# Splitting the second PLE-gate weight load in two and reordering the Vector sums that depend on it

A Trainium2 kernel in raw Bass, reviewed for correctness before it was run.

## The reference

~~~python
import jax, jax.numpy as jnp
from jax import lax
import numpy as np
D_MODEL = 1024
BATCH = 1
SEQ = 512
DEPTH = 1
DEC_BATCH = 8
DEC_SEQ = 8
PAST_LEN = 4096
PAGE_SIZE = 128
RET_H = 4
RET_DK = 64
RET_DV = 128
DN_H = 4
DN_DK = 128
DN_DV = 128
CONV_W = 4
CHUNK = 64
ROPE_BASE = 10000.0
N_GROUPS = 4
EXPERTS_PER_GROUP = 4
N_EXPERTS = N_GROUPS * EXPERTS_PER_GROUP
TOP_K = 2
D_EXPERT = 256
PLE_DIM = 256
EPS = 1e-6
RET_QK = RET_H * RET_DK
RET_VW = RET_H * RET_DV
DN_QK = DN_H * DN_DK
DN_VW = DN_H * DN_DV
DN_CONV_CH = 2 * DN_QK + DN_VW
IN_WIDTHS = (RET_QK, RET_QK, RET_VW, RET_VW, DN_CONV_CH, DN_VW, DN_H, DN_H, D_MODEL, D_MODEL)
IN_COLS = sum(IN_WIDTHS)
kernel_name = "hybrid_retention_gdn_hmoe_step"
def _split_points():
    pts, acc = [], 0
    for w in IN_WIDTHS[:-1]:
        acc += w
        pts.append(acc)
    return pts
def rmsnorm(x, g):
    xf = x.astype(jnp.float32)
    y = xf * lax.rsqrt(jnp.mean(xf * xf, axis=-1, keepdims=True) + EPS)
    return (y * g.astype(jnp.float32)).astype(x.dtype)
def rms_plain(xf):
    return xf * lax.rsqrt(jnp.mean(xf * xf, axis=-1, keepdims=True) + EPS)
def l2norm(xf):
    return xf * lax.rsqrt(jnp.sum(xf * xf, axis=-1, keepdims=True) + EPS)
def rotary(x, pos):
    half = x.shape[-1] // 2
    inv = 1.0 / (ROPE_BASE ** (jnp.arange(half, dtype=jnp.float32) / half))
    ang = pos.astype(jnp.float32)[:, None] * inv[None, :]
    cos, sin = jnp.cos(ang), jnp.sin(ang)
    x1, x2 = x[..., :half], x[..., half:]
    return jnp.concatenate([x1 * cos - x2 * sin, x1 * sin + x2 * cos], axis=-1)
def chunk_len(L):
    return CHUNK if L % CHUNK == 0 else L
def to_chunks(x, c):
    B, H, L = x.shape[:3]
    x = x.reshape((B, H, L // c, c) + x.shape[3:])
    return jnp.moveaxis(x, 2, 0)
def from_chunks(x):
    x = jnp.moveaxis(x, 0, 2)
    return x.reshape((x.shape[0], x.shape[1], -1) + x.shape[4:])
def retention(q, k, v, log_gamma, s0):
    c = chunk_len(q.shape[2])
    idx = jnp.arange(c, dtype=jnp.float32)
    diff = idx[:, None] - idx[None, :]
    causal = diff >= 0
    lg = log_gamma[:, None, None]
    decay = jnp.where(causal, jnp.exp(jnp.where(causal, diff, 0.0) * lg), 0.0)
    q_dec = jnp.exp((idx + 1.0)[None, :] * log_gamma[:, None])
    k_dec = jnp.exp((c - 1.0 - idx)[None, :] * log_gamma[:, None])
    chunk_dec = jnp.exp(c * log_gamma)
    def step(s, inp):
        qc, kc, vc = inp
        scores = jnp.einsum('bhid,bhjd->bhij', qc, kc) * decay
        o = (jnp.einsum('bhij,bhjv->bhiv', scores, vc)
             + jnp.einsum('bhid,bhdv->bhiv', qc * q_dec[..., None], s))
        s = s * chunk_dec[:, None, None] + jnp.einsum('bhjd,bhjv->bhdv', kc * k_dec[..., None], vc)
        return s, o
    s, o = lax.scan(step, s0, (to_chunks(q, c), to_chunks(k, c), to_chunks(v, c)))
    return from_chunks(o), s
def gated_delta(q, k, v, g, beta, s0):
    c = chunk_len(q.shape[2])
    dv = v.shape[-1]
    incl = jnp.tril(jnp.ones((c, c), dtype=bool))
    strict = jnp.tril(jnp.ones((c, c), dtype=bool), k=-1)
    eye = jnp.eye(c, dtype=jnp.float32)
    def step(s, inp):
        qc, kc, vc, gc, bc = inp
        G = jnp.cumsum(gc, axis=-1)
        diff = G[..., :, None] - G[..., None, :]
        dec = jnp.where(incl, jnp.exp(jnp.where(incl, diff, 0.0)), 0.0)
        kk = jnp.einsum('bhid,bhjd->bhij', kc, kc)
        a_mat = jnp.where(strict, kk * dec * bc[..., :, None], 0.0)
        eG = jnp.exp(G)[..., None]
        rhs = jnp.concatenate([bc[..., None] * vc, bc[..., None] * eG * kc], axis=-1)
        sol = lax.linalg.triangular_solve(eye + a_mat, rhs, left_side=True, lower=True,
                                          unit_diagonal=True)
        u_mat, w_mat = sol[..., :dv], sol[..., dv:]
        delta = u_mat - jnp.einsum('bhid,bhdv->bhiv', w_mat, s)
        qk = jnp.einsum('bhid,bhjd->bhij', qc, kc) * dec
        o = (jnp.einsum('bhid,bhdv->bhiv', qc * eG, s)
             + jnp.einsum('bhij,bhjv->bhiv', qk, delta))
        g_last = G[..., -1:]
        s = (s * jnp.exp(g_last)[..., None]
             + jnp.einsum('bhjd,bhjv->bhdv', kc * jnp.exp(g_last - G)[..., None], delta))
        return s, o
    s, o = lax.scan(step, s0, (to_chunks(q, c), to_chunks(k, c), to_chunks(v, c),
                               to_chunks(g, c), to_chunks(beta, c)))
    return from_chunks(o), s
def hybrid_layer(h, p_l, s_ret, s_dn, s_conv, positions,
                 norm_mix, w_in, conv_w, dn_a_log, dn_dt_bias, dn_norm,
                 w_ret_up, w_dn_up, w_out,
                 norm_ffn, w_router_group, b_router_group, w_router_expert, b_router_expert,
                 w_gate_up, w_down, norm_ple, w_ple_gate, w_ple_proj):
    B, L, _ = h.shape
    dt = h.dtype
    f32 = jnp.float32
    def heads(t, n):
        return t.reshape(B, L, n, -1).transpose(0, 2, 1, 3).astype(f32)
    u = rmsnorm(h, norm_mix)
    proj = jnp.einsum('bld,de->ble', u, w_in)
    rq, rk, rv, rg, dqkv, dz, da, db, gate_a, gate_b = jnp.split(proj, _split_points(), axis=-1)
    q = rotary(heads(rq, RET_H), positions) * (RET_DK ** -0.5)
    k = rotary(heads(rk, RET_H), positions)
    v = heads(rv, RET_H)
    log_gamma = jnp.log(1.0 - 2.0 ** (-5.0 - jnp.arange(RET_H, dtype=f32)))
    o_r, s_ret_new = retention(q, k, v, log_gamma, s_ret.astype(f32))
    o_r = rms_plain(o_r).transpose(0, 2, 1, 3).reshape(B, L, RET_VW)
    o_r = o_r * jax.nn.silu(rg.astype(f32))
    branch_a = jnp.einsum('blv,vd->bld', o_r.astype(dt), w_ret_up)
    xpad = jnp.concatenate([s_conv.astype(dt), dqkv], axis=1)
    conv = xpad[:, 0:L] * conv_w[0]
    for j in range(1, CONV_W):
        conv = conv + xpad[:, j:j + L] * conv_w[j]
    conv = jax.nn.silu(conv.astype(f32))
    conv_new = xpad[:, L:]
    cq, ck, cv = jnp.split(conv, [DN_QK, 2 * DN_QK], axis=-1)
    qd = l2norm(heads(cq, DN_H)) * (DN_DK ** -0.5)
    kd = l2norm(heads(ck, DN_H))
    vd = heads(cv, DN_H)
    g = -jnp.exp(dn_a_log.astype(f32)) * jax.nn.softplus(da.astype(f32) + dn_dt_bias.astype(f32))
    beta = jax.nn.sigmoid(db.astype(f32))
    o_d, s_dn_new = gated_delta(qd, kd, vd, g.transpose(0, 2, 1), beta.transpose(0, 2, 1),
                                s_dn.astype(f32))
    o_d = rms_plain(o_d) * dn_norm.astype(f32)
    o_d = o_d.transpose(0, 2, 1, 3).reshape(B, L, DN_VW) * jax.nn.silu(dz.astype(f32))
    branch_b = jnp.einsum('blv,vd->bld', o_d.astype(dt), w_dn_up)
    merged = jax.nn.sigmoid(gate_a) * branch_a + jax.nn.sigmoid(gate_b) * branch_b
    h = h + jnp.einsum('bld,de->ble', merged, w_out)
    u = rmsnorm(h, norm_ffn)
    grp_logits = (jnp.einsum('bld,dg->blg', u, w_router_group) + b_router_group).astype(f32)
    grp_prob = jax.nn.softmax(grp_logits, axis=-1)
    grp = jnp.argmax(grp_logits, axis=-1)
    p_grp = jnp.take_along_axis(grp_prob, grp[..., None], axis=-1)
    exp_logits = (jnp.einsum('bld,de->ble', u, w_router_expert) + b_router_expert).astype(f32)
    exp_logits = exp_logits.reshape(B, L, N_GROUPS, EXPERTS_PER_GROUP)
    in_grp = jnp.take_along_axis(exp_logits, grp[..., None, None], axis=2)[..., 0, :]
    top_v, top_i = lax.top_k(in_grp, TOP_K)
    w_top = jax.nn.softmax(top_v, axis=-1) * p_grp
    expert_id = grp[..., None] * EXPERTS_PER_GROUP + top_i
    combine = jnp.sum(jax.nn.one_hot(expert_id, N_EXPERTS, dtype=f32) * w_top[..., None], axis=-2)
    combine = combine.astype(dt)
    moe = jnp.zeros_like(h)
    for e in range(N_EXPERTS):
        gu = jnp.einsum('bld,df->blf', u, w_gate_up[e])
        hid = jax.nn.silu(gu[..., :D_EXPERT]) * gu[..., D_EXPERT:]
        moe = moe + combine[..., e:e + 1] * jnp.einsum('blf,fd->bld', hid, w_down[e])
    h = h + moe
    u = rmsnorm(h, norm_ple)
    gate = jax.nn.sigmoid(jnp.einsum('bld,de->ble', u, w_ple_gate))
    h = h + gate * jnp.einsum('blp,pd->bld', p_l, w_ple_proj)
    return h, s_ret_new, s_dn_new, conv_new
def setup_inputs(seed: int = 0) -> dict:
    key = jax.random.key(seed)
    ks = jax.random.split(key, 32)
    f32 = jnp.float32
    def nrm(k, shape, scale):
        return jax.random.normal(k, shape, f32) * scale
    def gain(k, shape):
        return 1.0 + 0.05 * jax.random.normal(k, shape, f32)
    dt_init = jax.random.uniform(ks[11], (DEPTH, DN_H), f32, 0.001, 0.1)
    return {
        "x_prompt": nrm(ks[0], (BATCH, SEQ, D_MODEL), 1.0),
        "x_sample": nrm(ks[1], (DEC_BATCH, DEC_SEQ, D_MODEL), 1.0),
        "p_prompt": nrm(ks[2], (DEPTH, BATCH, SEQ, PLE_DIM), 1.0),
        "p_sample": nrm(ks[3], (DEPTH, DEC_BATCH, DEC_SEQ, PLE_DIM), 1.0),
        "state_ret": nrm(ks[4], (DEPTH, DEC_BATCH, RET_H, RET_DK, RET_DV), 0.5),
        "state_dn": nrm(ks[5], (DEPTH, DEC_BATCH, DN_H, DN_DK, DN_DV), 0.1),
        "state_conv": nrm(ks[6], (DEPTH, DEC_BATCH, CONV_W - 1, DN_CONV_CH), 0.5),
        "norm_mix": gain(ks[7], (DEPTH, D_MODEL)),
        "w_in": nrm(ks[8], (DEPTH, D_MODEL, IN_COLS), D_MODEL ** -0.5),
        "conv_w": nrm(ks[9], (DEPTH, CONV_W, DN_CONV_CH), CONV_W ** -0.5),
        "dn_a_log": jnp.log(jax.random.uniform(ks[10], (DEPTH, DN_H), f32, 1.0, 16.0)),
        "dn_dt_bias": jnp.log(jnp.expm1(dt_init)),
        "dn_norm": gain(ks[12], (DEPTH, DN_DV)),
        "w_ret_up": nrm(ks[13], (DEPTH, RET_VW, D_MODEL), RET_VW ** -0.5),
        "w_dn_up": nrm(ks[14], (DEPTH, DN_VW, D_MODEL), DN_VW ** -0.5),
        "w_out": nrm(ks[15], (DEPTH, D_MODEL, D_MODEL), D_MODEL ** -0.5),
        "norm_ffn": gain(ks[16], (DEPTH, D_MODEL)),
        "w_router_group": nrm(ks[17], (DEPTH, D_MODEL, N_GROUPS), D_MODEL ** -0.5),
        "b_router_group": nrm(ks[18], (DEPTH, N_GROUPS), 0.01),
        "w_router_expert": nrm(ks[19], (DEPTH, D_MODEL, N_EXPERTS), D_MODEL ** -0.5),
        "b_router_expert": nrm(ks[20], (DEPTH, N_EXPERTS), 0.01),
        "w_gate_up": nrm(ks[21], (DEPTH, N_EXPERTS, D_MODEL, 2 * D_EXPERT), D_MODEL ** -0.5),
        "w_down": nrm(ks[22], (DEPTH, N_EXPERTS, D_EXPERT, D_MODEL), D_EXPERT ** -0.5),
        "norm_ple": gain(ks[23], (DEPTH, D_MODEL)),
        "w_ple_gate": nrm(ks[24], (DEPTH, D_MODEL, D_MODEL), D_MODEL ** -0.5),
        "w_ple_proj": nrm(ks[25], (DEPTH, PLE_DIM, D_MODEL), PLE_DIM ** -0.5),
        "norm_final": gain(ks[26], (D_MODEL,)),
    }
def reference(x_prompt, x_sample, p_prompt, p_sample, state_ret, state_dn, state_conv,
              norm_mix, w_in, conv_w, dn_a_log, dn_dt_bias, dn_norm,
              w_ret_up, w_dn_up, w_out,
              norm_ffn, w_router_group, b_router_group, w_router_expert, b_router_expert,
              w_gate_up, w_down, norm_ple, w_ple_gate, w_ple_proj, norm_final):
    f32 = jnp.float32
    bp, lp = x_prompt.shape[0], x_prompt.shape[1]
    ls = x_sample.shape[1]
    pos_prompt = jnp.arange(lp, dtype=jnp.int32)
    pos_sample = PAST_LEN + jnp.arange(ls, dtype=jnp.int32)
    zero_ret = jnp.zeros((bp, RET_H, RET_DK, RET_DV), f32)
    zero_dn = jnp.zeros((bp, DN_H, DN_DK, DN_DV), f32)
    zero_conv = jnp.zeros((bp, CONV_W - 1, DN_CONV_CH), x_prompt.dtype)
    hp, hs = x_prompt, x_sample
    ret_p, dn_p, conv_p, ret_s, dn_s, conv_s = [], [], [], [], [], []
    for i in range(DEPTH):
        weights = (norm_mix[i], w_in[i], conv_w[i], dn_a_log[i], dn_dt_bias[i], dn_norm[i],
                   w_ret_up[i], w_dn_up[i], w_out[i],
                   norm_ffn[i], w_router_group[i], b_router_group[i], w_router_expert[i],
                   b_router_expert[i], w_gate_up[i], w_down[i], norm_ple[i], w_ple_gate[i],
                   w_ple_proj[i])
        hp, r_p, d_p, c_p = hybrid_layer(hp, p_prompt[i], zero_ret, zero_dn, zero_conv,
                                         pos_prompt, *weights)
        hs, r_s, d_s, c_s = hybrid_layer(hs, p_sample[i], state_ret[i], state_dn[i],
                                         state_conv[i], pos_sample, *weights)
        ret_p.append(r_p)
        dn_p.append(d_p)
        conv_p.append(c_p)
        ret_s.append(r_s)
        dn_s.append(d_s)
        conv_s.append(c_s)
    y_prompt = rmsnorm(hp, norm_final)
    y_sample = rmsnorm(hs, norm_final)
    ret_prompt = jnp.stack(ret_p, axis=0)
    dn_prompt = jnp.stack(dn_p, axis=0)
    conv_prompt = jnp.stack(conv_p, axis=0)
    ret_sample = jnp.stack(ret_s, axis=0)
    dn_sample = jnp.stack(dn_s, axis=0)
    conv_sample = jnp.stack(conv_s, axis=0)
    return (y_prompt, y_sample, ret_prompt, dn_prompt, conv_prompt, ret_sample, dn_sample, conv_sample)
_drawn_inputs = setup_inputs
def setup_inputs(seed=0):
    import zlib
    import numpy as np
    out = dict(_drawn_inputs(seed))
    spreads = {}
    factors = {'dn_norm': 2.898, 'b_router_expert': 13.169, 'norm_ple': 6.814, 'b_router_group': 5.124}
    for name, (base, spread) in spreads.items():
        noise = np.random.default_rng([zlib.crc32(name.encode()), seed]).standard_normal(out[name].shape)
        drawn = base * np.exp(spread * noise) if base else spread * noise
        out[name] = __import__('jax').numpy.asarray(drawn.astype(out[name].dtype))
    for name, factor in factors.items():
        out[name] = (out[name] * factor).astype(out[name].dtype)
    return out
~~~

## The kernel before

This version passed the check below.

Parts that the change does not touch are left out, as marked.

~~~python
from contextlib import ExitStack
import numpy as np
import concourse.bass as bass
from concourse import mybir
F32 = mybir.dt.float32
U32 = mybir.dt.uint32
ALU = mybir.AluOpType
ACT = mybir.ActivationFunctionType
AX = mybir.AxisListType
P = 128
D = 1024
KD = D // P
LP, NB, LS = 512, 8, 8
TOK = LP + NB * LS
NT = 5
HALF = TOK // 2
H = 4
RDK, DK, DV = 64, 128, 128
CW = 4
NCONV = 12
NG, NE_G, NEXP, DE = 4, 4, 16, 256
CAP, BS = 96, 32
NPH = NEXP * CAP // P
NOV = 32
SLOTS = NEXP * CAP + NOV * BS
PAST = 4096
EPS = 1e-6
CHUNK_W = 4096
RING = 3
GAMMA = [1.0 - 2.0 ** (-5.0 - h) for h in range(H)]
LEVELS = [2, 4, 8, 16, 32, 64]
LAST = [0, 1, 2, 3, 4]
PG_SUMS = [("t1", 0), ("t2", 0), ("s1", 0), ("s2", 0), ("c11", 0), ("s4", 0), ("s3", 0), ("t4", 0), ("t3", 0), ("c12", 0), ("c21", 0), ("c22", 0),
           ("s1", 1), ("s2", 1), ("c11", 1), ("s4", 1), ("s3", 1), ("c12", 1), ("c21", 1), ("c22", 1), ("gain", 0), ("gain", 1)]
SUM_AT = {s: i + 1 for i, s in enumerate(PG_SUMS)}
PG_ORDER = ["p1", "p2", "p5", "u2", "p3", "p4", "p7"]
KEPT = {(name, q): 6 + 4 * q + i for q in range(2) for i, name in enumerate(["p1", "p5", "u2", "p4"])}
SQUARES = [("row", 0), ("row", 1), ("half", 0, 0), ("row", 2), ("half", 0, 1), ("row", 3), ("half", 1, 0), ("half", 1, 1), ("half", 2, 0),
           ("row", 4), ("half", 2, 1), ("half", 3, 0), ("half", 3, 1), ("half", 4, 0), ("half", 4, 1)]
MS_AT = {s: NT + i + 1 for i, s in enumerate(SQUARES)}
ROOTS = [("row", 0), ("row", 1), ("row", 2), ("last", 0), ("row", 3), ("last", 1), ("row", 4), ("last", 2), ("last", 3), ("last", 4)]
ROOT_AT = {s: NT + i + 1 for i, s in enumerate(ROOTS)}
HEADK = [(0, 1), (1, 2), (2, 4), (4, 6), (6, 8)]
ORDER = [4, 1, 0, 3, 2]
POS = {t: i for i, t in enumerate(ORDER)}
BIG = 3.0e38
NFAST = 8
FAST_BANK = [0, 1, 0, 2, 3, 2, 3]
def ntok(t):
    return P if t < 4 else NB * LS
def sides(t):
    return [(slice(0, P), slice(0, 512))] if t < 4 else [(slice(0, 64), slice(0, 256)), (slice(64, P), slice(256, 512))]
def levels(t):
    return LEVELS if t < 4 else [2, 4]
def second_half(t):
    return ("x2c" if POS[t] == 3 else "x2b", t)
def by_blocks(v, t):
    return v < 32 and v != levels(t)[-1]
def blocks_done(v, t):
    order = [(w, u) for w in LEVELS for u in range(NT) if w in levels(u) and by_blocks(w, u)]
    return NT + 1 + order.index((v, t))
def constant_tables():
    f = np.float32
    p = np.arange(P)
    c = {}
    c["ident"] = np.eye(P, dtype=f)
    c["ones"] = np.ones((P, P), f)
    c["eps"] = np.full((P, 1), EPS, f)
    c["epsq2"] = np.full((P, 1), EPS * EPS * DK, f)
    c["pick32"] = ((p[:, None] % 32) == np.arange(20)[None, :]).astype(f)
    c["tri"] = (p[:, None] <= p[None, :]).astype(f)
    same = (p[:64, None] // LS) == (p[None, :64] // LS)
    pad = lambda a: np.concatenate([a, np.zeros((P - a.shape[0],) + a.shape[1:], a.dtype)]).astype(f)
    c["tri_s"] = pad(same & (p[:64, None] <= p[None, :64]))
# ... lines 75 to 81 left out
    c["lev1t"] = np.tile(c["lev1"][:64].T, (2, 1))
    c["ident2"] = np.tile(np.eye(64, dtype=f), (2, 1))
# ... lines 84 to 116 left out
CHUNKS = ["qk", "v", "dq", "dk", "dv", "rg", "dz", "ga0", "ga1", "upr", "gb0", "gb1", "upd", "wo0", "wo1"]
# ... lines 118 to 209 left out
PAIR = {"ab", "tmv", "rS", "rO", "rN", "oN", "cv", "rg", "dz", "sUs", "wo"}
FIXED = {"ids", "wh", "wg", "sh", "tk", "pq"}
OWN = {"tmq", "ss", "xr"}
FAST = {"wx", "wy", "ux", "uy"}
KORD = [4, 5, 0, 1, 6, 7, 2, 3]
SINGLE = {"abT", "rt", "rtT", "cnt", "rTq", "rTk", "rO4", "rOt", "rU", "rUs", "gG", "gC", "gs", "gK", "gQ", "gA", "lY", "lX", "lT", "gV", "gk", "gW", "gU",
          "sD", "sDs", "sO", "sO4", "sOt", "sU", "x2a", "x2b", "x2c", "rank", "warm"}
CHUNK_OF = {"tmq": lambda s: 0, "tmv": lambda s: 1, "cv": lambda s: 2 + s[1] // 4, "rg": lambda s: 5, "dz": lambda s: 6,
            "wx": lambda s: (7, 8, 10, 11)[s[1] // 2], "wy": lambda s: (7, 8, 10, 11)[s[1] // 2], "ux": lambda s: (9, 12)[s[1]], "uy": lambda s: (9, 12)[s[1]],
            "wo": lambda s: 13 + s[2]}
ACT_EVAC = {"ss", "tmq", "tmv", "rTk", "rO", "sO", "rO4", "rOt", "sO4", "sOt", "cv", "rN", "oN", "rg", "gG", "gs", "ab", "x2a", "x2b", "rt", "gA", "lY", "gW", "gU", "dz",
            "wx", "ux", "pp"}
DVE_EVAC = {"xr", "abT", "rTq", "rS", "rU", "rUs", "gC", "gK", "gQ", "lX", "lT", "gV", "gk", "sD", "sDs", "sU", "sUs", "wo", "wy", "uy",
# ... lines 223 to 282 left out
def build(nc, a, o):
    plan = Plan()
    CAT, NCONST = const_layout()
    STEPS = plan.steps
    u_rows = nc.dram_tensor("u_rows", (TOK, D), F32, kind="Internal").ap()
    n_rows = nc.dram_tensor("n_rows", (2 * P, TOK), F32, kind="Internal").ap()
    y_slots = nc.dram_tensor("y_slots", (SLOTS, D), F32, kind="Internal").ap()
    with ExitStack() as ctx:
        def sb(name, shape, dt=F32):
            return ctx.enter_context(nc.sbuf_tensor(name, shape, dt))
        sems = {}
        def sem(name):
            if name not in sems:
                sems[name] = ctx.enter_context(nc.semaphore(name))
            return sems[name]
        const = sb("const", [P, NCONST])
        HEAD = 2 * P + 1
# ... lines 300 to 315 left out
        RINGO, UT, OR, CS, SQ, RR, MISC = 0, 12288, 16896, 19200, 26112, 27264, 28416
        BLK = MISC + 612
        MEM = BLK + 36 * 512
# ... lines 319 to 361 left out
        E_ = [(slot(8 + t) if t < 4 else slot(21)) for t in range(NT)]
        AT_ = [(slot(12 + t) if t < 4 else slot(21) + 256) for t in range(NT)]
        X_ = [(slot(16 + t) if t < 4 else slot(22)) for t in range(NT)]
        XT_ = [(slot(23 + t) if t < 4 else slot(31)) for t in range(NT)]
        Y_ = [(slot(27 + t) if t < 4 else slot(31) + 256) for t in range(NT)]
        MSK = [slot(32), slot(33)]
        A = [hb(Am_[t], t) for t in range(NT)]
        D2 = [hb(D2_[t], t) for t in range(NT)]
        E = [hb(E_[t], t, P) for t in range(NT)]
# ... lines 371 to 373 left out
        AD = [packed(AT_[t], t) for t in range(NT)]
        A21 = [view(AT_[t] + 256, H, 64, n=64) for t in range(4)]
        X = [packed(X_[t], t) for t in range(NT)]
        Gr = [hb(X_[t], t, P) for t in range(NT)]
        XT = [hb(XT_[t], t) for t in range(NT)]
        Y = [packed(Y_[t], t) for t in range(NT)]
        XD = [packed(Y_[t] + 256, t) if t < 4 else XT[t] for t in range(NT)]
        masked = [slot(32) + 256 * i for i in range(4)]
        U_ = [(slot(0 + t) if t < 4 else slot(34)) for t in range(NT)]
        U = [view(U_[t], H, DV, n=ntok(t)) for t in range(NT)]
        nwT = [hb(AT_[t], t, P) for t in range(NT)]
        KD_ = [(slot(16 + t) if t < 4 else slot(35)) for t in range(NT)]
# ... lines 386 to 429 left out
        SCR = RINGO + 8192
# ... lines 431 to 443 left out
        eid = view(MISC, 2 * NT, 2 * NEXP).rearrange("p (t j) (v e) -> p t j v e", t=NT, v=2)
        rsl = view(MISC + 480, NPH)
        rsl_ov = view(MISC + 496, NOV)
        rov = view(MISC + 560, 1)
# ... lines 448 to 470 left out
        placef = kr[:, 0].rearrange("p t h -> p (t h)").rearrange("p (a b) -> p a b", a=2)
        ids = sb("ids", [P, NPH], U32)
        ids_ov = sb("ids_ov", [P, NOV], U32)
        idx1 = sb("idx1", [P, 1], U32)
        wcomb = sb("wcomb", [P, 2, NT])
        ms = sb("ms", [P, 3, NT])
        WB = [BLK + 6144, BLK, BLK + 12288, RINGO]
# ... lines 478 to 486 left out
        yb = [view(UT + D * i, D) for i in range(2)]
        w_pg = [view(at, KD, 512) for at in (BLK, BLK + 12288)]
        ga = [[view(BLK + 8192 + 2048 * i + D * j, D) for j in range(2)] for i in range(2)]
        yout = [view(BLK + 4096 + D * i, D) for i in range(2)]
# ... lines 491 to 499 left out
        pair = [ctx.enter_context(nc.psum_tensor(f"pair{i}", [P, 2, 512], F32)) for i in range(2)]
        single = [ctx.enter_context(nc.psum_tensor(f"single{i}", [P, 512], F32)) for i in range(4)]
# ... lines 502 to 556 left out
        def _(sp):
# ... lines 558 to 581 left out
                if e == 0:
                    sp.wait_ge(sem("mT"), 6)
                    sp.wait_ge(sem("mTv"), 2)
                    sp.wait_ge(sem("sd_stored"), 16)
                if e == 2:
                    load_dn(e)
                    sp.wait_ge(sem("xg0"), 16)
                if e == 3:
                    sp.wait_ge(sem("xg1"), 16)
                load_gu(e)
                if e != 2:
                    load_dn(e)
                if e == 0:
                    mm_wait(sp, ("sx", 1, 1))
                    sp.dma_start(w_proj.rearrange("p k c -> p (k c)"), a["w_proj"]).then_inc(sem("ld_p"), 16)
                    mm_wait(sp, ("sx", 1, 2))
                    sp.dma_start(pT, a["pT"]).then_inc(sem("ld_p"), 16)
            def store(p):
                sp.wait_ge(sem("y_ready"), 2 * p + 2)
                sp.dma_start(y_slots[p * P:p * P + P, :], yb[p % 2]).then_inc(sem(f"y_stored{p % 2}"), 16)
            def load_ov(e):
                sp.dma_start(w_gu_flat[0], a["w_gu"][bass.ds(e * P, P), :]).then_inc(sem("ov_w"), 16)
                sp.dma_start(w_dn_ov.rearrange("p k c -> p (k c)"), a["w_down"][bass.ds(e * P, P), :]).then_inc(sem("ov_w"), 16)
            for p in range(NPH - 2):
                if p == 4:
                    sp.wait_ge(sem("ov_ready"), 3)
                    n_ov = sp.value_load(ovi[0:1, NOV:NOV + 1], min_val=0, max_val=NOV)
                    e_ov = sp.value_load(ovi[0:1, 0:1], min_val=0, max_val=NEXP - 1)
                sp.wait_ge(sem("gu_mm"), p + 1)
                for e in range(NEXP - 4):
                    if last_phase(e) == p:
                        load_gu(e + 4)
                if p:
                    store(p - 1)
                for e in range(NEXP - 4):
                    if last_phase(e) == p - 1:
                        load_dn(e + 4)
            load_ov(e_ov)
            sp.wait_ge(sem("xT_mm"), NPH)
            sp.dma_start(w_pg[0], a["w_pg0"].rearrange("k p c -> p k c")).then_inc(sem("w_pg"), 16)
            sp.wait_ge(sem("gu_mm"), NPH)
            sp.dma_start(w_pg[1], a["w_pg1"].rearrange("k p c -> p k c")).then_inc(sem("w_pg"), 16)
            with sp.If(n_ov > 1):
                with sp.Fori(1, n_ov) as i:
                    sp.wait_ge(sem("ov_free"), i)
                    load_ov(sp.value_load(ovi[0:1, bass.ds(i, 1)], min_val=0, max_val=NEXP - 1))
            sp.wait_ge(sem("h3"), 2)
            sp.wait_ge(sem("w_pg"), 32)
            sp.dma_start(nfin, a["norm_final"]).then_inc(sem("w_pg"), 16)
            for k, t in enumerate(LAST):
                sp.wait_ge(sem("y_out"), k + 1)
                if k < 4:
                    sp.dma_start(o["y"][t * P:t * P + ntok(t), :], yout[k % 2][0:ntok(t), :]).then_inc(sem(f"out{k % 2}"), 16)
                else:
                    sp.dma_start(o["y"][t * P:t * P + ntok(t), 0:512], yout[k % 2][0:ntok(t), 0:512]).then_inc(sem("out0"), 16)
                    sp.wait_ge(sem("y_half"), 1)
                    sp.dma_start(o["y"][t * P:t * P + ntok(t), 512:D], yout[k % 2][0:ntok(t), 512:D]).then_inc(sem("out0"), 16)
            sp.wait_ge(sem("out0"), 64)
            sp.wait_ge(sem("out1"), 32)
        @block.tensor
        def _(pe):
            def bank_free(s):
                prev = plan.before[s]
                if prev is not None and prev[0] != "warm":
                    ev_wait(pe, prev)
            def chunk(s):
                n = CHUNK_OF[s[0]](s)
                if n:
                    pe.wait_ge(sem(f"ring{n % RING}"), 16 * (n // RING + (n % RING > 0)))
                return ring[n % RING]
            def gemm_channels(s, w, rhs, kk, fresh=True):
                pb = pair[plan.buf[s]]
                for k in range(kk):
                    for hf in range(2):
                        last = nc.tensor.matmul(pb[:, hf, 0:HALF], w(k), rhs[:, k, hf * HALF:(hf + 1) * HALF],
                                                start=(k == 0), stop=(k == kk - 1))
                last.then_inc(s_mm, 1)
            pe.wait_ge(sem("rtmp_ones"), 1)
            for i in range(4):
                nc.tensor.matmul(single[3][:, 0:256], rtmp[:, 0:P], rtmp[:, 0:256], start=True, stop=True)
            for s in STEPS:
                k0 = s[0]
                if s not in plan.mm:
                    continue
                bank_free(s)
                if s == ("rS", 0):
                    pe.wait_ge(sem("ld_const"), 16)
                if s == ("cv", 0):
                    pe.wait_ge(sem("uT"), NT)
# ... lines 671 to 1138 left out
            def down(p):
# ... lines 1140 to 1146 left out
                for n in range(2):
                    for k in range(2):
                        for e, _, g in blocks_of(p):
                            last = nc.tensor.matmul(pair[p % 2][BS * g:BS * g + BS, n, :], hT[p % 2][:, k, BS * g:BS * g + BS],
                                                    w_dn[e % 4][:, k, n * 512:(n + 1) * 512], start=(k == 0), stop=(k == 1))
                    if p == NPH - 1 and n == 0:
                        ov_hT(0)
                last.then_inc(sem("dn_mm"), 1)
# ... lines 1155 to 1179 left out
            xpose(0)
            for p in range(NPH):
                pe.wait_ge(sem("xT" if p else "xT_half"), p + 1)
                for e in experts_of(p):
# ... lines 1184 to 1194 left out
                last.then_inc(sem("gu_mm"), 1)
                if 0 < p < NPH - 1:
                    xpose(p + 1)
                if p == 1:
                    overflow_ids()
                if p == NPH - 1:
                    ov_xpose(0)
                if p:
# ... lines 1203 to 1207 left out
            ov_gu(0)
            down(NPH - 1)
            ov_down(0)
            n_ov = pe.value_load(ovi[0:1, NOV:NOV + 1], min_val=0, max_val=NOV)
# ... lines 1212 to 1217 left out
            def p_product(t):
                n = ntok(t)
                if t == 1:
                    pe.wait_ge(sem("y_ready"), 2 * NPH)
                elif t > 2:
                    pe.wait_ge(sem("pp"), t - 1)
                for hf in range(2):
                    for k in range(2):
                        for rows, cols in sides(t):
                            last = nc.tensor.matmul(pair[t % 2][rows, hf, cols], pT[:, k, t * P:t * P + n],
                                                    w_proj[:, k, hf * 512 + cols.start:hf * 512 + cols.stop], start=(k == 0), stop=(k == 1))
                last.then_inc(sem("pp_mm"), 1)
            for t in range(1, NT - 1):
                p_product(t)
            def u3_transpose(k):
                t, n = LAST[k], ntok(LAST[k])
                pe.wait_ge(sem("h3"), k + 2 if k else 1)
                if k >= 2:
                    pe.wait_ge(sem("u3T"), 2 * k - 2)
                for c in range(KD):
                    if k == 0 and c == 4:
                        pe.wait_ge(sem("h3"), 2)
                    out = single[2 * (k % 2) + c // 4][:, (c % 4) * n:(c % 4 + 1) * n]
                    last = nc.tensor.transpose(out, h2[0:n, t, c * P:(c + 1) * P], C("ident")[0:n, 0:n])
                last.then_inc(sem("u3_mm"), 1)
            p_product(NT - 1)
            u3_transpose(0)
            def gate_part(bank, rows, weights, start):
                for c in range(4):
                    last = nc.tensor.matmul(bank, rows(c), weights(c), start=(start and c == 0), stop=(c == 3), skip_group_check=True)
                return last
            for q in range(2):
                bank_a, bank_b, bank_c = pg_bank[q]
                first, second = (lambda c: u3T[:, c, 2 * q * P:2 * q * P + P]), (lambda c: u3T[:, c, 2 * q * P + P:2 * q * P + 2 * P])
                pe.wait_ge(sem("u3T"), 4 * q + 1)
                pe.wait_ge(sem("w_pg"), 32)
                pe.wait_ge(sem("pp"), 4 + q)
                gate_part(bank_a, first, lambda c: w_pg[0][:, c, :], True).then_inc(sem("pg_mm"), 1)
                u3_transpose(2 * q + 1)
                pe.wait_ge(sem("u3T"), 4 * q + 2)
                if q:
                    pe.wait_ge(sem("pp"), KEPT["p4", 0])
                gate_part(bank_b, lambda c: first(c + 4), lambda c: w_pg[0][:, c + 4, :], True).then_inc(sem("pg_mm"), 1)
                pe.wait_ge(sem("pp"), 5)
                pe.wait_ge(sem("pg_sum"), SUM_AT["s1", q])
                gate_part(bank_c, lambda c: pg_s1[q][:, c, :], lambda c: pg_t1[:, c, :], True).then_inc(sem("pg_mm"), 1)
                pe.wait_ge(sem("pp"), KEPT["p1", q])
                pe.wait_ge(sem("pg_sum"), SUM_AT["s2", q])
                gate_part(bank_a, lambda c: pg_s2[q][:, c, :], lambda c: pg_t2[:, c, :], False).then_inc(sem("pg_mm"), 1)
                u3_transpose(2 * q + 2)
                pe.wait_ge(sem("pp"), KEPT["p5", q])
                pe.wait_ge(sem("pg_sum"), SUM_AT["s4", q])
                gate_part(bank_c, lambda c: pg_s4[q][:, c, :], lambda c: w_pg[1][:, c + 4, :], False).then_inc(sem("pg_mm"), 1)
                pe.wait_ge(sem("pg_sum"), max(SUM_AT["t4", 0], SUM_AT["c11", q]))
                gate_part(bank_b, lambda c: second(c + 4), lambda c: pg_t4[:, c, :], True).then_inc(sem("pg_mm"), 1)
                pe.wait_ge(sem("pp"), KEPT["u2", q])
                pe.wait_ge(sem("pg_sum"), max(SUM_AT["t3", 0], SUM_AT["s3", q]))
                gate_part(bank_a, second, lambda c: pg_t3[c // 2][:, c % 2, :], False).then_inc(sem("pg_mm"), 1)
            pe.wait_ge(sem("u3T"), 2 * NT)
            for hf in range(2):
                if hf:
                    pe.wait_ge(sem("pp"), KEPT["p4", 1])
                for c in range(KD):
                    for rows, cols in sides(4):
                        last = nc.tensor.matmul(pair[1][rows, hf, cols], u3T[:, c, 4 * P:TOK], w_pg[hf][:, c, cols],
                                                start=(c == 0), stop=(c == KD - 1))
                last.then_inc(sem("pg_mm"), 1)
        @block.scalar
        def _(act):
            act.dma_start(vec[:, :], a["vec"]).then_inc(sem("ld_vec"), 16)
            act.dma_start(w_ab[:, :, :], a["w_ab"]).then_inc(sem("ld_small"), 16)
            act.dma_start(w_rt[:, :, :], a["w_rt"]).then_inc(sem("ld_small"), 16)
            act.dma_start(cst, a["state_conv"]).then_inc(sem("ld_small"), 16)
            link_n = [0]
            def link(ins):
                link_n[0] += 1
                ins.then_inc(sem("act_link"), 1)
                act.wait_ge(sem("act_link"), link_n[0])
            copy = lambda out, in_, scale=1.0: nc.scalar.activation(out, in_, ACT.Copy, scale=scale)
            for s in STEPS:
                k0 = s[0]
                if k0 == "ss":
                    for k in range(KD):
                        act.wait_ge(sem(f"ld_x{[k < hi for _, hi in HEADK].index(True)}"), 16)
                        nc.scalar.activation(xsq[:, k, :], uT[:, k, :], ACT.Square).then_inc(sem("xsq"), 1)
                    act.wait_ge(sem("ld_head"), 16)
                    mm_wait(act, s)
                    for hf in range(2):
                        last = nc.scalar.activation(rr[0][:, hf * HALF:(hf + 1) * HALF], ss_bank[hf], ACT.Sqrt, bias=C("eps"), scale=1.0 / D)
# ... lines 1307 to 1533 left out
            def y_evac(b, e_done, stored):
# ... lines 1535 to 1537 left out
                copy(yb[b][:, 0:512], pair[b][:, 0, :]).then_inc(sem("y_ready"), 1)
                if e_done < NPH:
                    copy(yb[b][:, 512:D], pair[b][:, 1, :]).then_inc(sem("y_ready"), 1)
                if e_done > NPH - 3:
                    act.wait_ge(sem("y_ready"), 2 * e_done)
                    act.dma_start(y_slots[(e_done - 1) * P:e_done * P, :], yb[b]).then_inc(sem(f"y_stored{b}"), 16)
            def expert_act(p):
                act.wait_ge(sem("gu_mm"), p + 1)
                nc.scalar.activation(sgt[p % 2], single[3][:, 0:DE], ACT.Silu, scale=rsl[:, p:p + 1]).then_inc(sem("silu"), 1)
                stored = 16 * ((p - 1) // 2) or None
                if 0 < p < NPH - 1:
                    y_evac((p - 1) % 2, p, stored)
                act.wait_ge(sem("hT_mm"), p + 1)
                copy(hT[p % 2], single[2][:, 0:2 * P].rearrange("p (k w) -> p k w", k=2)).then_inc(sem("hT"), 1)
                if p == NPH - 1:
                    y_evac((p - 1) % 2, p, stored)
            for p in range(NPH):
                expert_act(p)
                if p == 1:
# ... lines 1557 to 1568 left out
            ov_silu(0)
            y_evac((NPH - 1) % 2, NPH, 16 * ((NPH - 1) // 2))
            ov_y(0, slice(NEXP * CAP, NEXP * CAP + BS))
            n_ov = act.value_load(ovi[0:1, NOV:NOV + 1], min_val=0, max_val=NOV)
# ... lines 1573 to 1593 left out
            def gate(k, hf):
                t, n = LAST[k], ntok(LAST[k])
                act.wait_ge(sem("r3"), k + 1)
                if k < 4:
                    act.wait_ge(sem("pg_sum"), SUM_AT[("c11", "c12", "c21", "c22")[2 * (k % 2) + hf], k // 2])
                    half = sgp[k % 2][:, 512 * hf:512 * hf + 512]
                    last = nc.scalar.activation(half, half, ACT.Sigmoid, scale=ms[:, 2, t:t + 1])
# ... lines 1601 to 1667 left out
        def _(dve):
            V = nc.vector
# ... lines 1670 to 1686 left out
            for s in STEPS:
# ... lines 1688 to 1711 left out
                elif k0 == "abT":
# ... lines 1713 to 1718 left out
                    link(V.tensor_scalar(sm[:, 1, :, :], sm[:, 0, :, :], -1.0, None, ALU.mult))
                    V.tensor_tensor(sm[:, 1, :, :], sm[:, 1, :, :], sm[:, 0, :, :], ALU.max).then_inc(sem("ab_abs"), 1)
                    dve.wait_ge(sem("ab_act"), 1)
                    link(V.scalar_tensor_tensor(out=sm[:, 0, :, :].rearrange("p t h -> p (t h)"),
                                                in0=sm[:, 0, :, :].rearrange("p t h -> p (t h)"), scalar=0.0,
                                                in1=sm[:, 1, :, :].rearrange("p t h -> p (t h)"), op0=ALU.max, op1=ALU.add))
                    link(V.tensor_tensor(gl[:, :, :], sm[:, 0, :, :], glast[:, 0, :].unsqueeze(1).broadcast_to([P, NT, H]), ALU.mult))
                    V.tensor_scalar(gl[:, :, :], gl[:, :, :], -1.0, None, ALU.mult).then_inc(sem("g_beta"), 1)
# ... lines 1727 to 1820 left out
                elif k0 == "gD":
                    t, n = s[1], ntok(s[1])
                    ev_wait(dve, ("gG", t))
                    for h in range(H):
                        V.tensor_scalar(A[t][:, h, :], Gr[t][0:n, h, :], gcum[0:n, t, h:h + 1], 0.0, ALU.subtract, ALU.max)
                        last = V.tensor_scalar(D2[t][:, h, :], Gr[t][0:n, h, :], gcum[0:n, t, h:h + 1], 0.0, ALU.subtract, ALU.min)
                    last.then_inc(sem("gdiff"), 1)
# ... lines 1828 to 2151 left out
                elif k0 == "ids" and s[1] == ORDER[-1]:
# ... lines 2153 to 2155 left out
                    for v, dst in enumerate((ids, rsl)):
                        src = idp[0][:, NEXP * v:NEXP * v + NEXP].rearrange("p (i e) -> p i e", e=4)
                        to = dst[:, 0:NPH].rearrange("p (i q) -> p i q", q=3)
                        for q in range(3):
                            for e, lo, at, n in runs[q]:
# ... lines 2161 to 2163 left out
                elif k0 == "cnt":
                    mm_wait(dve, s)
                    V.tensor_scalar(ov[:, 0, :], single[plan.buf[s]][:, 0:NEXP], float(BS - 1 - CAP), 0.0, ALU.add, ALU.max).then_inc(ev(k0), 1)
                    ev_wait(dve, s)
            two = lambda x: x[:, :, :].rearrange("p t j -> p (t j)")
# ... lines 2169 to 2243 left out
            x_evac(1, 2, xT, sem("xT"))
            for p in range(NPH):
                expert_dve(p)
                if 0 < p < NPH - 1:
                    x_evac(p + 1, p + 2, xT, sem("xT"))
                if p == 0:
# ... lines 2250 to 2266 left out
            ov_hid(0)
            dve.wait_ge(sem("dn_mm"), NPH)
            dve.wait_ge(sem("y_stored1"), 16 * ((NPH - 1) // 2))
            V.tensor_copy(yb[1][:, 512:D], pair[1][:, 1, :]).then_inc(sem("y_ready"), 1)
            dve.wait_ge(sem("ov_ready"), 3)
            n_ov = dve.value_load(ovi[0:1, NOV:NOV + 1], min_val=0, max_val=NOV)
            with dve.If(n_ov > 1):
                with dve.Fori(1, n_ov) as i:
                    ov_x(i)
                    ov_hid(i)
            def combine(k):
                t, n = LAST[k], ntok(LAST[k])
                for j in range(2):
                    dve.wait_ge(sem(f"ga{j}{k % 2}"), 16 * (k // 2 + 1))
                    for cols in ([slice(0, 512), slice(512, D)] if j and k == 0 else [slice(0, D)]):
                        ins = V.scalar_tensor_tensor(out=h2[0:n, t, cols], in0=ga[k % 2][j][0:n, cols], scalar=wcomb[0:n, j, POS[t]:POS[t] + 1],
                                                     in1=h2[0:n, t, cols], op0=ALU.mult, op1=ALU.add)
                        if j == 0:
                            link(ins)
                        else:
                            ins.then_inc(sem("h3"), 1)
            def u3_evac(k):
                t, n = LAST[k], ntok(LAST[k])
                dve.wait_ge(sem("u3_mm"), k + 1)
                for hf in range(2):
                    V.tensor_tensor(u3T[:, 4 * hf:4 * hf + 4, t * P:t * P + n], single[2 * (k % 2) + hf][:, 0:4 * n].rearrange("p (k w) -> p k w", k=4),
                                    bc(g_ple[:, 4 * hf:4 * hf + 4], P, 4, n), ALU.mult).then_inc(sem("u3T"), 1)
            def r3(k):
                t, n = LAST[k], ntok(LAST[k])
                dve.wait_ge(sem("ms_root"), ROOT_AT["row", k])
                V.reciprocal(ms[0:n, 2, t:t + 1], ms[0:n, 1, t:t + 1]).then_inc(sem("r3"), 1)
            def gated(k, hf):
                t, n = LAST[k], ntok(LAST[k])
                h = slice(512 * hf, 512 * hf + 512)
                dve.wait_ge(sem("sgp"), 2 * k + hf + 1)
                link(V.tensor_tensor(sgp[k % 2][0:n, h], sgp[k % 2][0:n, h], pp[t][0:n, h], ALU.mult))
                V.tensor_tensor(h2[0:n, t, h], h2[0:n, t, h], sgp[k % 2][0:n, h], ALU.add).then_inc(sem("h4"), 1)
                if k == NT - 1:
                    dve.wait_ge(sem("out0"), 32)
                    dve.wait_ge(sem("h4"), 2 * k + hf + 1)
                    V.tensor_tensor(yout[0][0:n, h], h2[0:n, t, h], nfin[0:n, h], ALU.mult).then_inc(sem("pg_sum"), 1)
            def mean0(k):
                t, n = LAST[k], ntok(LAST[k])
                dve.wait_ge(sem("ms"), MS_AT["half", k, 0])
                V.tensor_scalar(rs[0:n, 1, t:t + 1], rs[0:n, 2, t:t + 1], 1.0 / D, EPS, ALU.mult, ALU.add).then_inc(sem("mean0"), 1)
            def finish(k):
                t, n = LAST[k], ntok(LAST[k])
                if k == 0:
                    dve.wait_ge(sem("w_pg"), 48)
                dve.wait_ge(sem("ms_root"), ROOT_AT["last", k])
                rec = V.reciprocal(ms[0:n, 2, t:t + 1], ms[0:n, 1, t:t + 1])
                if k < NT - 1:
                    link(rec)
                    if k >= 2:
                        dve.wait_ge(sem(f"out{k % 2}"), 16 * (k // 2))
                    V.scalar_tensor_tensor(out=yout[k % 2][0:n, :], in0=h2[0:n, t, :], scalar=ms[0:n, 2, t:t + 1], in1=nfin[0:n, :],
                                           op0=ALU.mult, op1=ALU.mult).then_inc(sem("y_out"), 1)
                else:
                    rec.then_inc(sem("r_last"), 1)
                    dve.wait_ge(sem("r_last"), 1)
                    dve.wait_ge(sem("pg_sum"), SUM_AT["gain", 1])
                    V.tensor_scalar(yout[0][0:n, 0:512], yout[0][0:n, 0:512], ms[0:n, 2, t:t + 1], None, ALU.mult).then_inc(sem("y_out"), 1)
            w11, w12, w22 = w_pg[0][:, 0:4, :], w_pg[1][:, 0:4, :], w_pg[1][:, 4:8, :]
            def weights_1_2():
                dve.wait_ge(sem("w_pg"), 32)
                V.tensor_tensor(pg_t1, w12, w11, ALU.subtract).then_inc(sem("pg_sum"), 1)
                dve.wait_ge(sem("pg_sum"), SUM_AT["t1", 0])
                V.tensor_tensor(pg_t2, w22, pg_t1, ALU.subtract).then_inc(sem("pg_sum"), 1)
            def weights_4():
                dve.wait_ge(sem("pg_sum"), SUM_AT["t2", 0])
                V.tensor_tensor(pg_t4, w_pg[0][:, 4:8, :], pg_t2, ALU.subtract).then_inc(sem("pg_sum"), 1)
            def weights_3():
                dve.wait_ge(sem("pp"), 5)
                V.tensor_tensor(pg_t3[0], w22[:, 0:2, :], w12[:, 0:2, :], ALU.subtract)
                V.tensor_tensor(pg_t3[1], w22[:, 2:4, :], w12[:, 2:4, :], ALU.subtract).then_inc(sem("pg_sum"), 1)
            def rows(q, second, half):
                return u3T[:, 4 * half:4 * half + 4, 2 * q * P + P * second:2 * q * P + P * second + P]
            def rows_1_2(q):
                dve.wait_ge(sem("u3T"), 4 * q + 4)
                V.tensor_tensor(pg_s1[q], rows(q, 1, 0), rows(q, 1, 1), ALU.add).then_inc(sem("pg_sum"), 1)
                dve.wait_ge(sem("pg_sum"), SUM_AT["s1", q])
                V.tensor_tensor(pg_s2[q], pg_s1[q], rows(q, 0, 0), ALU.subtract).then_inc(sem("pg_sum"), 1)
            def rows_4_3(q):
                dve.wait_ge(sem("pg_sum"), SUM_AT["s2", q])
                V.tensor_tensor(pg_s4[q], rows(q, 0, 1), pg_s2[q], ALU.subtract).then_inc(sem("pg_sum"), 1)
                V.tensor_tensor(rows(q, 1, 0), rows(q, 0, 0), rows(q, 1, 0), ALU.subtract).then_inc(sem("pg_sum"), 1)
            def out(name, q):
                after, k, hf, kept, bank = {"c11": ("p2", 0, 0, "p1", 1), "c12": ("p3", 0, 1, "u2", 2),
                                            "c21": ("p7", 1, 0, "p4", 0), "c22": ("p7", 1, 1, "p5", 0)}[name]
                h = sgp[k][:, 512 * hf:512 * hf + 512]
                dve.wait_ge(sem("pg_mm"), 7 * q + PG_ORDER.index(after) + 1)
                dve.wait_ge(sem("pp"), KEPT[kept, q])
                V.tensor_tensor(h, pg_bank[q][bank], h, ALU.add).then_inc(sem("pg_sum"), 1)
            weights_1_2()
            combine(0)
            u3_evac(0)
            combine(1)
            r3(0)
            u3_evac(1)
            rows_1_2(0)
            r3(1)
            out("c11", 0)
            rows_4_3(0)
            weights_4()
            gated(0, 0)
            combine(2)
            weights_3()
            u3_evac(2)
            r3(2)
            out("c12", 0)
            combine(3)
            gated(0, 1)
            mean0(0)
            finish(0)
            out("c21", 0)
            out("c22", 0)
            r3(3)
            gated(1, 0)
            u3_evac(3)
            rows_1_2(1)
            gated(1, 1)
            mean0(1)
            out("c11", 1)
            rows_4_3(1)
            finish(1)
            combine(4)
            gated(2, 0)
            u3_evac(4)
            r3(4)
            out("c12", 1)
            gated(2, 1)
            mean0(2)
            finish(2)
            out("c21", 1)
            out("c22", 1)
            gated(3, 0)
            gated(3, 1)
            mean0(3)
            finish(3)
            gated(4, 0)
            mean0(4)
            gated(4, 1)
            finish(4)
        @block.gpsimd
        def _(pool):
            G = nc.gpsimd
            G.memset(qz, 0.0).then_inc(sem("zeroed"), 1)
            pool.wait_ge(sem("ld_const"), 16)
            for s in STEPS:
                k0 = s[0]
                if k0 == "tmq":
                    t, n = s[1], ntok(s[1])
                    ev_wait(pool, s)
                    if t >= 2:
                        mm_wait(pool, ("rTk", t - 2))
                        pool.wait_ge(sem("rkdec"), t - 1)
                    x4 = qk[t][0:n, :].rearrange("p (h a w) -> p h a w", h=2 * H, a=2)
                    r4 = rot[t % 2][0:n, :].rearrange("p (h a w) -> p h a w", h=2 * H, a=2)
                    m4 = rtmp[0:n, :].rearrange("p (h a w) -> p h a w", h=2 * H, a=2)
                    cos = C("cos", n).rearrange("p (t w) -> p t w", t=NT)[:, t, :]
                    sin = C("sin", n).rearrange("p (t a w) -> p t a w", t=NT, a=2)
# ... lines 2428 to 2565 left out
                elif k0 == "ids" and s[1] == ORDER[-1]:
                    pool.wait_ge(sem("u_rows"), 16 * NT)
            for p in range(NPH):
                if p < 3:
                    pool.wait_ge(sem("ids"), p + 1)
# ... lines 2571 to 2589 left out
            pool.wait_ge(sem("ov_stored"), 16)
            pool.wait_ge(sem("dn_mm"), NPH)
            pool.wait_ge(sem("placed"), 1)
            pool.wait_ge(sem("y_stored0"), 16 * ((NPH + 1) // 2))
            pool.wait_ge(sem("y_stored1"), 16 * (NPH // 2))
            for k, t in enumerate(LAST):
                n = ntok(t)
# ... lines 2597 to 2606 left out
def kernel(x_prompt, x_sample, p_prompt, p_sample, state_ret, state_dn, state_conv, norm_mix, w_in, conv_w, dn_a_log,
# ... lines 2608 to 2611 left out
    A_ = np.asarray
# ... lines 2613 to 2635 left out
    a["w_proj"] = tiles(A_(w_ple_proj[0]), D)[0]
    a["w_pg0"], a["w_pg1"] = (A_(w_ple_gate[0])[:, c:c + 512].reshape(KD, P, 512) for c in (0, 512))
    wide = lambda w_: np.concatenate([w_, np.zeros((D, 32 - w_.shape[1]), np.float32)], 1).reshape(KD, P, 32).transpose(1, 0, 2)
    a["w_ab"] = wide(ab)
# ... lines 2640 to 2650 left out
    ins = {k: nc.dram_tensor("in_" + k, v_.shape, mybir.dt.from_np(v_.dtype), kind="ExternalInput").ap() for k, v_ in a.items()}
    shapes = {"y": (TOK, D), "ret_prompt": (P, 2, DV), "ret_sample": (P, NB, 2, DV), "dn_prompt": (DK, H, DV),
              "dn_sample": (DK, NB, H, DV), "conv": (P, NCONV, 27)}
    outs = {k: nc.dram_tensor("out_" + k, sh, F32, kind="ExternalOutput").ap() for k, sh in shapes.items()}
# ... lines 2655 to 2665 left out
~~~

## The change

The second half of the PLE gate weight, `w_pg[1]`, now arrives as two DMAs. Rows 0 to 3 are requested as soon as the expert buffer is free. Rows 4 to 7 are requested only after the last expert outputs are stored, so those stores do not compete with a transfer that is not needed yet. The Strassen-style sums are split to match: `t1` needs only the first part and stays early, while `t2` moves behind the row sum `s1`. The semaphore totals and the `PG_SUMS` order are updated accordingly.

~~~diff
--- before.py
+++ after.py
@@ -29,9 +29,9 @@
 RING = 3
 GAMMA = [1.0 - 2.0 ** (-5.0 - h) for h in range(H)]
 LEVELS = [2, 4, 8, 16, 32, 64]
 LAST = [0, 1, 2, 3, 4]
-PG_SUMS = [("t1", 0), ("t2", 0), ("s1", 0), ("s2", 0), ("c11", 0), ("s4", 0), ("s3", 0), ("t4", 0), ("t3", 0), ("c12", 0), ("c21", 0), ("c22", 0),
+PG_SUMS = [("t1", 0), ("s1", 0), ("t2", 0), ("s2", 0), ("c11", 0), ("s4", 0), ("s3", 0), ("t4", 0), ("t3", 0), ("c12", 0), ("c21", 0), ("c22", 0),
            ("s1", 1), ("s2", 1), ("c11", 1), ("s4", 1), ("s3", 1), ("c12", 1), ("c21", 1), ("c22", 1), ("gain", 0), ("gain", 1)]
 SUM_AT = {s: i + 1 for i, s in enumerate(PG_SUMS)}
 PG_ORDER = ["p1", "p2", "p5", "u2", "p3", "p4", "p7"]
 KEPT = {(name, q): 6 + 4 * q + i for q in range(2) for i, name in enumerate(["p1", "p5", "u2", "p4"])}
@@ -619,15 +619,18 @@
             load_ov(e_ov)
             sp.wait_ge(sem("xT_mm"), NPH)
             sp.dma_start(w_pg[0], a["w_pg0"].rearrange("k p c -> p k c")).then_inc(sem("w_pg"), 16)
             sp.wait_ge(sem("gu_mm"), NPH)
-            sp.dma_start(w_pg[1], a["w_pg1"].rearrange("k p c -> p k c")).then_inc(sem("w_pg"), 16)
+            sp.dma_start(w_pg[1][:, 0:4, :], a["w_pg1"][0:4].rearrange("k p c -> p k c")).then_inc(sem("w_pg"), 16)
             with sp.If(n_ov > 1):
                 with sp.Fori(1, n_ov) as i:
                     sp.wait_ge(sem("ov_free"), i)
                     load_ov(sp.value_load(ovi[0:1, bass.ds(i, 1)], min_val=0, max_val=NEXP - 1))
+            sp.wait_ge(sem("y_stored0"), 16 * ((NPH + 1) // 2))
+            sp.wait_ge(sem("y_stored1"), 16 * (NPH // 2))
+            sp.dma_start(w_pg[1][:, 4:8, :], a["w_pg1"][4:8].rearrange("k p c -> p k c")).then_inc(sem("w_pg"), 16)
             sp.wait_ge(sem("h3"), 2)
-            sp.wait_ge(sem("w_pg"), 32)
+            sp.wait_ge(sem("w_pg"), 48)
             sp.dma_start(nfin, a["norm_final"]).then_inc(sem("w_pg"), 16)
             for k, t in enumerate(LAST):
                 sp.wait_ge(sem("y_out"), k + 1)
                 if k < 4:
@@ -1261,9 +1264,9 @@
                 pe.wait_ge(sem("pp"), 5)
                 pe.wait_ge(sem("pg_sum"), SUM_AT["s1", q])
                 gate_part(bank_c, lambda c: pg_s1[q][:, c, :], lambda c: pg_t1[:, c, :], True).then_inc(sem("pg_mm"), 1)
                 pe.wait_ge(sem("pp"), KEPT["p1", q])
-                pe.wait_ge(sem("pg_sum"), SUM_AT["s2", q])
+                pe.wait_ge(sem("pg_sum"), max(SUM_AT["t2", 0], SUM_AT["s2", q]))
                 gate_part(bank_a, lambda c: pg_s2[q][:, c, :], lambda c: pg_t2[:, c, :], False).then_inc(sem("pg_mm"), 1)
                 u3_transpose(2 * q + 2)
                 pe.wait_ge(sem("pp"), KEPT["p5", q])
                 pe.wait_ge(sem("pg_sum"), SUM_AT["s4", q])
@@ -2311,9 +2314,9 @@
                 V.tensor_scalar(rs[0:n, 1, t:t + 1], rs[0:n, 2, t:t + 1], 1.0 / D, EPS, ALU.mult, ALU.add).then_inc(sem("mean0"), 1)
             def finish(k):
                 t, n = LAST[k], ntok(LAST[k])
                 if k == 0:
-                    dve.wait_ge(sem("w_pg"), 48)
+                    dve.wait_ge(sem("w_pg"), 64)
                 dve.wait_ge(sem("ms_root"), ROOT_AT["last", k])
                 rec = V.reciprocal(ms[0:n, 2, t:t + 1], ms[0:n, 1, t:t + 1])
                 if k < NT - 1:
                     link(rec)
@@ -2326,11 +2329,13 @@
                     dve.wait_ge(sem("r_last"), 1)
                     dve.wait_ge(sem("pg_sum"), SUM_AT["gain", 1])
                     V.tensor_scalar(yout[0][0:n, 0:512], yout[0][0:n, 0:512], ms[0:n, 2, t:t + 1], None, ALU.mult).then_inc(sem("y_out"), 1)
             w11, w12, w22 = w_pg[0][:, 0:4, :], w_pg[1][:, 0:4, :], w_pg[1][:, 4:8, :]
-            def weights_1_2():
+            def weights_1():
                 dve.wait_ge(sem("w_pg"), 32)
                 V.tensor_tensor(pg_t1, w12, w11, ALU.subtract).then_inc(sem("pg_sum"), 1)
+            def weights_2():
+                dve.wait_ge(sem("w_pg"), 48)
                 dve.wait_ge(sem("pg_sum"), SUM_AT["t1", 0])
                 V.tensor_tensor(pg_t2, w22, pg_t1, ALU.subtract).then_inc(sem("pg_sum"), 1)
             def weights_4():
                 dve.wait_ge(sem("pg_sum"), SUM_AT["t2", 0])
@@ -2340,11 +2345,12 @@
                 V.tensor_tensor(pg_t3[0], w22[:, 0:2, :], w12[:, 0:2, :], ALU.subtract)
                 V.tensor_tensor(pg_t3[1], w22[:, 2:4, :], w12[:, 2:4, :], ALU.subtract).then_inc(sem("pg_sum"), 1)
             def rows(q, second, half):
                 return u3T[:, 4 * half:4 * half + 4, 2 * q * P + P * second:2 * q * P + P * second + P]
-            def rows_1_2(q):
+            def rows_1(q):
                 dve.wait_ge(sem("u3T"), 4 * q + 4)
                 V.tensor_tensor(pg_s1[q], rows(q, 1, 0), rows(q, 1, 1), ALU.add).then_inc(sem("pg_sum"), 1)
+            def rows_2(q):
                 dve.wait_ge(sem("pg_sum"), SUM_AT["s1", q])
                 V.tensor_tensor(pg_s2[q], pg_s1[q], rows(q, 0, 0), ALU.subtract).then_inc(sem("pg_sum"), 1)
             def rows_4_3(q):
                 dve.wait_ge(sem("pg_sum"), SUM_AT["s2", q])
@@ -2356,15 +2362,17 @@
                 h = sgp[k][:, 512 * hf:512 * hf + 512]
                 dve.wait_ge(sem("pg_mm"), 7 * q + PG_ORDER.index(after) + 1)
                 dve.wait_ge(sem("pp"), KEPT[kept, q])
                 V.tensor_tensor(h, pg_bank[q][bank], h, ALU.add).then_inc(sem("pg_sum"), 1)
-            weights_1_2()
+            weights_1()
             combine(0)
             u3_evac(0)
             combine(1)
             r3(0)
             u3_evac(1)
-            rows_1_2(0)
+            rows_1(0)
+            weights_2()
+            rows_2(0)
             r3(1)
             out("c11", 0)
             rows_4_3(0)
             weights_4()
@@ -2382,9 +2390,10 @@
             out("c22", 0)
             r3(3)
             gated(1, 0)
             u3_evac(3)
-            rows_1_2(1)
+            rows_1(1)
+            rows_2(1)
             gated(1, 1)
             mean0(1)
             out("c11", 1)
             rows_4_3(1)
~~~

## The check

The check is the build for the chip, then a run in the instruction-level simulator with its race detector on. The run must end, and the outputs must be finite and agree with the reference within bounds. The ways it can end:

A. it passes
B. a data race: two accesses to the same memory (SBUF, PSUM or DRAM) that nothing orders, a PSUM bank conflict among them
C. a semaphore race: a wait that different increments can meet, or an increment or clear that is not ordered with a wait and can change what the wait sees
D. deadlock or hang: instructions wait on each other for ever, whether the build finds the cycle, the simulator stops, or the run times out
E. NaN or inf turns up in an output or on the way
F. wrong values: finite, but they differ from the reference by more than the check allows
G. a read of memory that was never written or still holds another tile's data, or an access out of bounds
H. the build refuses the kernel: no space, an operand or instruction that the hardware rules do not allow, or a check of the builder such as low-precision accumulation
I. the chip stops the program with an error

## The review, before the run

**`w_pg` semaphore (highest risk).** Before the change, two DMAs (16 + 16) could be in flight, and every early wait asked for 32, their full sum. The `nfin` load came only after `sp.wait_ge(sem("w_pg"), 32)`. No increment outside those two could help meet 32.

Now three DMAs of 16 can be outstanding: `w_pg[0]`, `w_pg[1][:, 0:4, :]` and `w_pg[1][:, 4:8, :]`. Between the second and the third, apart from the `ov_free` waits of the overflow loop, SP waits only for `y_stored0` and `y_stored1`. With NPH = 12 both waits are for 96. These values come from the stores of `yb`. Their chain runs through `dn_mm`, `y_ready` and the ACT store, and nothing in the shown part of it waits on `w_pg`. So the third DMA can start while either of the first two is unfinished.

`weights_1` waits `dve.wait_ge(sem("w_pg"), 32)` and reads `w12` and `w11`. PE waits for 32 before `p1` and reads `w_pg[0]`. The value 32 can be made of DMAs 1+2, 1+3 or 2+3. With 1+3, `w12` may not have landed. With 2+3, `w11` may not have landed.

Issue order on SP does not help. The Trainium skill's DMA page says completion is not FIFO per issuing engine, and that two in-flight DMAs sharing a semaphore can satisfy a wait early. Nor is the third DMA ordered after the DVE or PE wait: SP does not wait for `h3` until after issuing it. The likely simulated timing may deliver the first two in time, but no edge enforces it. The surrounding code keeps such streams apart with `ring{n % RING}`, `out{k % 2}` and `ga{j}{k % 2}`.

**Later `w_pg` waits.** 48 is the sum of the first three DMAs. `nfin` is issued after SP sees 48, so `weights_2` is unambiguous. `finish(0)` waits for 64 = 4 × 16. Safe.

**`pg_sum`.** DVE now issues t1, s1, t2, s2, c11, s4, s3, t4, and the new `PG_SUMS` gives 1 to 8 in that order. The `s1` wait is 2 and implies t1 for `p5`. For `u2` the wait is max(3, 4) = 4 at q = 0, and 14 at q = 1. Later positions are unchanged. Splitting `rows_1_2(1)` keeps its order. Safe.

**PE read of `w_pg[1][:, c + 4, :]` in `p3`.** PE waits for s4, which DVE issues after `weights_2` waited for 48. The final tile-4 product is later still. Ordered transitively.

**Reuse of the SBUF under `w_pg[1]`.** It occupies BLK+12288 to BLK+16384, and the late part starts at BLK+14336. Both DMAs follow `sp.wait_ge(sem("gu_mm"), NPH)`, so the last expert reads are done. `ga` ends at BLK+12288 and `yout` ends at BLK+6144, so neither overlaps. `pg_t2` is written later than before, before its only readers.

**Deadlock.** `y_stored0` and `y_stored1` each receive six stores: phases 0, 2, …, 10 and 1, 3, …, 11. That is 96, so both waits can be met. The phase-11 store needs ACT and DVE work that precedes the new DVE wait. SP needs no `h3` before the third DMA. PE can run `p1`, `u3_transpose(1)` and `p2` without t2, so `u3_evac(1)` completes before `weights_2`. The overflow loop precedes the new SP waits and does not depend on them.

**Shapes and numerics.** `a["w_pg1"][0:4]` and `[4:8]` are (4, 128, 512); rearranged to p, k, c they match the destination slices. The arithmetic is unchanged and every row of `w_pg[1]` is still loaded once.

**Least trusted place:** the wait for 32 on `w_pg` while the third DMA on that semaphore is not ordered behind the first two. A separate semaphore for the late part, or `sp.wait_ge(sem("w_pg"), 32)` before it, would close the gap. The check runs with the race detector on, so a wait with several possible sets of increments is the likeliest first report.

Chances: A 24%, B 8%, C 62%, D 2%, E 1%, F 1%, G 1%, H 1%, I 0%.

Forecast: C.

## The result

The version failed with a semaphore race.

~~~text
SemaphoreRace: SP (I-239) increments semaphore 138:w_pg from 32 to 48 and is not ordered after DVE (I-6669)'s wait for it >= 32, which can be met by SP (I-197) (incremented it to 16), SP (I-199) (incremented it to 32) and also by SP (I-199) (incremented it to 32) and this update: on hardware the wait may pass after either.
~~~

## The repair

A later version passed the same check. Against the failing version:

~~~diff
--- before.py
+++ after.py
@@ -621,18 +621,19 @@
             sp.dma_start(w_pg[0], a["w_pg0"].rearrange("k p c -> p k c")).then_inc(sem("w_pg"), 16)
             sp.wait_ge(sem("gu_mm"), NPH)
             sp.dma_start(w_pg[1][:, 0:4, :], a["w_pg1"][0:4].rearrange("k p c -> p k c")).then_inc(sem("w_pg"), 16)
             with sp.If(n_ov > 1):
                 with sp.Fori(1, n_ov) as i:
                     sp.wait_ge(sem("ov_free"), i)
                     load_ov(sp.value_load(ovi[0:1, bass.ds(i, 1)], min_val=0, max_val=NEXP - 1))
             sp.wait_ge(sem("y_stored0"), 16 * ((NPH + 1) // 2))
             sp.wait_ge(sem("y_stored1"), 16 * (NPH // 2))
+            sp.wait_ge(sem("w_pg"), 32)
             sp.dma_start(w_pg[1][:, 4:8, :], a["w_pg1"][4:8].rearrange("k p c -> p k c")).then_inc(sem("w_pg"), 16)
             sp.wait_ge(sem("h3"), 2)
             sp.wait_ge(sem("w_pg"), 48)
             sp.dma_start(nfin, a["norm_final"]).then_inc(sem("w_pg"), 16)
             for k, t in enumerate(LAST):
                 sp.wait_ge(sem("y_out"), k + 1)
                 if k < 4:
                     sp.dma_start(o["y"][t * P:t * P + ntok(t), :], yout[k % 2][0:ntok(t), :]).then_inc(sem(f"out{k % 2}"), 16)
                 else:
~~~

## Why

**The fault.** Four DMAs now count on `w_pg`, each adding 16. In SP's code order they are `w_pg[0]`, `w_pg[1][:, 0:4, :]`, `w_pg[1][:, 4:8, :]` and `nfin`. The consumers of the first two still wait for 32: `weights_1` with `dve.wait_ge(sem("w_pg"), 32)`, and PE before `p1` with `pe.wait_ge(sem("w_pg"), 32)`.

Between the second and the third DMA, apart from the `ov_free` waits of the overflow loop, SP waits only for `y_stored0` and `y_stored1`, each at 96. Those two waits show that the expert outputs are stored. They do not show that the first two weight loads have landed, because no expert store in the shown code depends on `w_pg`.

Nor do they hold SP back until DVE has passed its wait. The last store needs `y_ready` at 24. DVE's part of that is the copy `V.tensor_copy(yb[1][:, 512:D], pair[1][:, 1, :])`, which comes before `weights_1()` in DVE's code. So SP may issue the third DMA before DVE reaches its wait, and while the first two are still in flight.

**The message.** Counted against the shown SP code, `I-197` and `I-199` are the first two loads, to 16 and to 32. `I-239`, from 32 to 48, is the third; `nfin` would go from 48 to 64. The only DVE wait for 32 on `w_pg` in the shown code is the one in `weights_1`.

The detector names two sets that meet it. They are `I-197` with `I-199`, the intended pair, and `I-199` with `I-239`, in which `w_pg[0]` is missing. In the second case `pg_t1` would be computed from `w11` data that may not have landed.

The values 16, 32 and 48 in the message follow code order in this run, so the message itself does not show that stale data was read. It reports that the order is not enforced.

The version before had no such second set. It had two loads, and `nfin` was issued only after `sp.wait_ge(sem("w_pg"), 32)`. The change raised that wait to 48 and put a new DMA in front of it with no corresponding wait.

**The repair.** One line is added: `sp.wait_ge(sem("w_pg"), 32)` directly before the third DMA. When SP passes it, only the first two DMAs have been issued on `w_pg`, so 32 means that both have fully landed. The third DMA can add nothing before then. Any set of increments that brings the count to 32 must therefore contain both loads.

This is a cure and not a silencing. The third DMA still need not follow DVE's wait, but it can no longer stand in for a load that DVE needs. PE's wait for 32 before `p1` is covered by the same line. The new wait cannot form a cycle, since SP waits only for its own earlier DMAs.

Nothing else changed in the repair. The later waits at 48 and 64, the new `PG_SUMS` order, the `max(SUM_AT["t2", 0], SUM_AT["s2", q])` wait and the split of the sums stand as they were, and that version passed.

**Not settled.** The message names one alternative pair; whether the first load with the third would also have been reported is not shown. Nor is whether PE's wait would have been reported next. A separate semaphore for the late part would also separate the counts (not run). How close in time the loads come is not shown.

## On a chip

It could do harm on a chip: the Trainium skill's DMA page says that DMAs in flight on one semaphore can fill each other's counts, and it records stale reads on trn2 from that cause. Here `weights_1` or PE's `p1` could then read part of the gate weight before it lands, giving wrong values in `y`. How often the first two loads would still be in flight when the third is issued is not shown.

## The review in hindsight

The forecast was right. The deciding step was to count the DMAs that can be outstanding before the wait for 32, and to list what could make up that value: "The value 32 can be made of DMAs 1+2, 1+3 or 2+3." The tool printed the intended pair and the pair 2+3.

The review also closed the two ways out. It checked that the shown part of the `y_stored` chain does not wait on `w_pg`. It also noted that SP waits for `h3` only after issuing the third DMA, so the DVE wait is not ordered ahead of it. It did not let issue order on one engine count as completion order.

The second remedy it offered, `sp.wait_ge(sem("w_pg"), 32)` before the late part, is the line the repair added. The places it called safe, including the `pg_sum` order and the totals of 48 and 64, are unchanged in the version that passed.

## What to carry to other kernels

When one DMA is split in two on a shared semaphore, recount every wait on that semaphore. For each wait, list all DMAs on that semaphore that can have been issued before the wait passes, not only those that come first in code order. If the wait's value is less than the sum of all their increments, check whether a later DMA can stand in for an earlier one. Here the cure was to make the issuing engine wait for the earlier total before it issues the later DMA. For a wait on some other semaphore, check whether it implies that the earlier DMAs have landed or that every consumer has passed its wait.
